# A change to a kernel

A Trainium2 kernel in Tile for eight cores. Each change is traced through the code before it is run; then its result is given, and at the end why.

## The inputs

From the reference program:

~~~python
D_MODEL = 2048
BATCH = 1
SEQ = 256
DEPTH = 1
DEC_BATCH = 1
DEC_SEQ = 256
PAST_LEN = 128
GRID_W = 64
NA_HEADS = 8
NA_HEAD_DIM = 128
NA_WIN_H = 8
NA_WIN_W = 16
MLA_HEADS = 8
Q_LORA = 512
KV_LORA = 512
NOPE_DIM = 128
ROPE_DIM = 64
V_DIM = 128
ROPE_BASE = 10000.0
Q_BLOCK = 128
N_EXPERTS = 16
EC_CAPACITY = 2
EXPERT_FF = 1024
EPS = 1e-6
NA_WIDTH = NA_HEADS * NA_HEAD_DIM
MLA_WIDTH = MLA_HEADS * V_DIM
MIX_WIDTH = NA_WIDTH + MLA_WIDTH
QK_DIM = NOPE_DIM + ROPE_DIM
P_TOTAL = 3 * NA_WIDTH + Q_LORA + KV_LORA + ROPE_DIM
SPLITS = (NA_WIDTH, 2 * NA_WIDTH, 3 * NA_WIDTH, 3 * NA_WIDTH + Q_LORA, 3 * NA_WIDTH + Q_LORA + KV_LORA)
kernel_name = 'hymba_na_mla_expert_choice_encoder'
_drawn_inputs = setup_float32
def setup_float32(seed: int = 0) -> dict:
    key = jax.random.key(0)
    ks = jax.random.split(key, 24)
    f32 = jnp.float32
    L = DEPTH
    def nrm(k, shape, fan_in):
        return jax.random.normal(k, shape, f32) * (fan_in ** -0.5)
    def gain(k, shape):
        return 1.0 + 0.05 * jax.random.normal(k, shape, f32)
    return {
        'x_prompt': jax.random.normal(ks[0], (BATCH, SEQ, D_MODEL), f32),
        'x_sample': jax.random.normal(ks[1], (DEC_BATCH, DEC_SEQ, D_MODEL), f32),
        'norm1_g': gain(ks[2], (L, D_MODEL)),
        'w_in': nrm(ks[3], (L, D_MODEL, P_TOTAL), D_MODEL),
        'na_q_norm': gain(ks[4], (L, NA_HEAD_DIM)),
        'na_k_norm': gain(ks[5], (L, NA_HEAD_DIM)),
        'na_rpb': 0.02 * jax.random.normal(ks[6], (L, NA_HEADS, 2 * NA_WIN_H - 1, 2 * NA_WIN_W - 1), f32),
        'q_a_norm': gain(ks[7], (L, Q_LORA)),
        'w_q_up': nrm(ks[8], (L, Q_LORA, MLA_HEADS * QK_DIM), Q_LORA),
        'kv_a_norm': gain(ks[9], (L, KV_LORA)),
        'w_kv_up': nrm(ks[10], (L, KV_LORA, MLA_HEADS * (NOPE_DIM + V_DIM)), KV_LORA),
        'mla_qn_norm': gain(ks[11], (L, NOPE_DIM)),
        'mla_qr_norm': gain(ks[12], (L, ROPE_DIM)),
        'mla_kn_norm': gain(ks[13], (L, NOPE_DIM)),
        'mla_kr_norm': gain(ks[14], (L, ROPE_DIM)),
        'na_out_norm': gain(ks[15], (L, NA_WIDTH)),
        'mla_out_norm': gain(ks[16], (L, MLA_WIDTH)),
        'w_out': nrm(ks[17], (L, MIX_WIDTH, D_MODEL), MIX_WIDTH),
        'norm2_g': gain(ks[18], (L, D_MODEL)),
        'w_router': nrm(ks[19], (L, D_MODEL, N_EXPERTS), D_MODEL),
        'w_gate': nrm(ks[20], (L, N_EXPERTS, D_MODEL, EXPERT_FF), D_MODEL),
        'w_up': nrm(ks[21], (L, N_EXPERTS, D_MODEL, EXPERT_FF), D_MODEL),
        'w_down': nrm(ks[22], (L, N_EXPERTS, EXPERT_FF, D_MODEL), EXPERT_FF),
    }
def setup_float32(seed=0):
    import zlib
    import numpy as np
    out = dict(_drawn_inputs(seed))
    spreads = {}
    factors = {'na_rpb': 3.702,
     'mla_qr_norm': 3.684,
     'mla_kr_norm': 3.103,
     'mla_qn_norm': 4.958,
     'mla_kn_norm': 4.629,
     'norm2_g': 2.785}
    for name, (base, spread) in spreads.items():
        noise = np.random.default_rng([zlib.crc32(name.encode()), seed]).standard_normal(out[name].shape)
        drawn = base * np.exp(spread * noise) if base else spread * noise
        out[name] = __import__('jax').numpy.asarray(drawn.astype(out[name].dtype))
    for name, factor in factors.items():
        out[name] = (out[name] * factor).astype(out[name].dtype)
    return out
def setup_inputs():
    return {k: jnp.asarray(v).astype(jnp.bfloat16) for k, v in setup_float32(0).items()}
~~~

## The kernel

This version passes the check below. Parts that the changes do not touch are left out, as marked.

~~~python
import numpy as np
from concourse import bass, mybir
CORES = ("core_a", "core_b", "hbm")
F32 = mybir.dt.float32
BF = mybir.dt.bfloat16
F16 = mybir.dt.float16
ACT = mybir.ActivationFunctionType
ALU = mybir.AluOpType
# ... lines 9 to 16 stand in the diff
        "q_a_norm": (None, ("core_b", "hbm")),
        "kv_a_norm": (None, ("core_b", "hbm")),
        "w_q_up": (None, None, CORES),
        "w_kv_up": (None, None, CORES),
        "na_out_norm": (None, CORES),
        "mla_out_norm": (None, CORES),
        "w_out": (None, None, CORES),
        "w_gate": (None, CORES, None, None),
        "w_up": (None, CORES, None, None),
        "w_down": (None, CORES, None, None),
    }
def _tables():
    i = np.arange(256)
    inv = (1.0 / (np.float32(10000.0) ** (np.arange(16, dtype=np.float32) / np.float32(16)))).astype(np.float32)
    ar = (i // 64).astype(np.float32)[:, None] * inv
    ac = (i % 64).astype(np.float32)[:, None] * inv
    tab = np.zeros((128, 256), np.float32)
    for d in range(64):
        a = ar if d < 32 else ac
        j = d % 16
        tab[d] = np.cos(a[:, j])
        tab[64 + d] = np.sin(a[:, j]) * (-1.0 if d % 32 < 16 else 1.0)
# ... lines 39 to 41 left out
    slot = (np.arange(128) % 32 + 1).astype(np.float32)[:, None]
# ... lines 43 to 50 left out
def kernel(tc, ins, outs):
    nc = tc.nc
    pid = nc.partition_id()
    tab, eye, dup, rsum, slot, erep = _tables()
    erep_t = erep
    iota = np.tile(np.arange(1, 33, dtype=np.float32)[None], (128, 1))
    half8 = np.zeros((128, 2), np.float32)
    half8[:4, 0] = 1 / 512.0
    half8[4:8, 1] = 1 / 512.0
    d_eye = nc.inline_tensor(eye, name="c_eye")
    cst = np.concatenate([tab, dup, rsum, slot, iota, half8], axis=1)
    d_cst = nc.inline_tensor(np.ascontiguousarray(cst), name="c_cst")
    d_erep = nc.inline_tensor(erep_t, name="c_erep")
    own = np.zeros((8, 128, 72), np.float32)
    for c in range(8):
        own[c, :, 0] = float(c >= 4)
        own[c, :, 1:65] = tab[:, (c % 4) * 64:(c % 4) * 64 + 64]
        for sx in range(2):
            for e in range(2):
                own[c, sx * 32 + 2 * c + e, 65 + sx * 2 + e] = 1.0
    d_own = nc.inline_tensor(own.reshape(8 * 128, 72), name="c_own")
# ... lines 72 to 86 stand in the diff
            S.activation(out=out, in_=in_, func=ACT.Ln, scale=scale, bias=bias)
# ... lines 88 to 97 stand in the diff
        S.dma_start(out=gr[0:16], in_=ins["norm1_g"][0].rearrange("(k p) -> k p", p=128))
        G.dma_start(out=eyef[:], in_=d_eye[:, :])
        nc.sync.dma_start(out=wl[:], in_=win[:, :, bass.ds(pid * 128 + 3072, 128)])
        for s, k in enumerate(("x_prompt", "x_sample")):
            xv = ins[k][0].rearrange("(t p) d -> p t d", p=128)
            for t in range(2):
                nc.sync.dma_start(out=x[:, 2 * s + t], in_=xv[:, t])
        eyeb = sb.tile([128, 128], BF, name="eyeb")
        V.tensor_copy(out=eyeb[:], in_=eyef[:])
        eyeh = sb.tile([128, 128], F16, name="eyeh")
        V.tensor_copy(out=eyeh[:], in_=eyef[:])
        S.dma_start(out=gr[40:41], in_=ins["q_a_norm"][0:1, :])
        S.dma_start(out=gr[41:42], in_=ins["kv_a_norm"][0:1, :])
        owt = sb.tile([128, 72], F32, name="owt")
        G.dma_start(out=owt[:], in_=d_own[bass.ds(pid * 128, 128), :])
        cstt = sb.tile([128, 435], F32, name="cstt")
        G.dma_start(out=cstt[:], in_=d_cst[:, :])
        flg, tabo = owt[:, 0:1], owt[:, 1:65]
        esel = owt[0:48, 65:69].rearrange("p (s e) -> p s e", s=2)
        tabt, dupt, rsumt = cstt[:, 0:256], cstt[:, 256:384], cstt[:, 384:400]
        slott, iotat, half8t = cstt[:, 400:401], cstt[:, 401:433], cstt[0:8, 433:435]
        nc.sync.dma_start(out=wpe[:], in_=win[:, :, 4096:4160])
        for i in range(3):
            nc.sync.dma_start(out=wqkv[:, i], in_=win[:, :, bass.ds(pid * 128 + 1024 * i, 128)])
        for r, n in ((32, "na_q_norm"), (33, "na_k_norm"), (34, "mla_qn_norm"), (35, "mla_kn_norm"),
                     (38, "na_out_norm"), (39, "mla_out_norm")):
            G.dma_start(out=gr[r:r + 1], in_=ins[n][0:1, :])
        for r, n in ((36, "mla_qr_norm"), (37, "mla_kr_norm")):
            G.dma_start(out=gr[r:r + 1, 0:64], in_=ins[n][0:1, :])
            src = ins[n][0:1, :].rearrange("o (a b c) -> o a b c", a=2, b=2)
            dst = gr[r:r + 1, 64:128].rearrange("o (a b c) -> o a b c", a=2, b=2)
# ... lines 129 to 139 stand in the diff
        V.memset(onesb[:], 1.0)
        onesf = sb.tile([128, 128], F32, name="onesf")
        V.memset(onesf[:], 1.0)
        chunks = []
        wge = [ins["w_gate"][0, e].rearrange("(k p) f -> p k f", p=128) for e in range(2)]
        wue = [ins["w_up"][0, e].rearrange("(k p) f -> p k f", p=128) for e in range(2)]
        wde = [ins["w_down"][0, e].rearrange("(k p) f -> p k f", p=128) for e in range(2)]
        order = [(src[e][:, kq * 2:kq * 2 + 2]) for kq in range(8) for src in (wge, wue) for e in range(2)]
# ... lines 148 to 162 stand in the diff
        T.transpose(p[:], gr[0:16], eyeb[:16, :16])
# ... lines 164 to 179 stand in the diff
                for kk in range(8):
                    T.transpose(p[:, kk], x[:, t, (k + kk) * 128:(k + kk + 1) * 128], eyeb[:])
                if k == 0 and t < 3:
                    S.copy(out=xT[:, k:k + 8, t * 128:(t + 1) * 128], in_=p[:])
                else:
# ... lines 185 to 191 stand in the diff
        for w in (lhi, llo):
            for k in range(16):
                mm(lat_ps[:], lhsT=w[:, k], rhs=xT[:, k], start=n == 0, stop=n == 31)
                n += 1
        p = ps((128, 48), BF)
        T.transpose(p[:], gr[:], eyeb[:48, :48])
        V.tensor_copy(out=gc[:], in_=p[:])
        gl = sb.tile([128, 1], F32, name="gl")
        V.tensor_tensor(out=gl[:], in0=gc[:, 41:42], in1=gc[:, 40:41], op=ALU.subtract)
        V.scalar_tensor_tensor(out=gl[:], in0=gl[:], scalar=flg, in1=gc[:, 40:41], op0=ALU.mult, op1=ALU.add)
        tq = sb.tile([128, 256], F32, name="tq")
        V.tensor_scalar(out=tq[:], in0=tabt, scalar1=gc[:, 36:37], scalar2=None, op0=ALU.mult)
# ... lines 204 to 214 stand in the diff
        for t in (phi, plo):
            tv = t[:].rearrange("p k (h a b c) -> p k h a b c", h=2, a=2, b=2)
            for b in range(2):
                for a in range(2):
                    G.tensor_copy(out=tv[:, :, 1, a, b], in_=tv[:, :, 0, a, 1 - b])
        gw = wqkv[:].bitcast(F16)
        for i in range(3):
            G.tensor_tensor(out=gw[:, i], in0=wqkv[:, i], in1=g1b, op=ALU.mult)
        ms1 = sb.tile([128, 4], F32, name="ms1")
        V.tensor_scalar(out=ms1[:], in0=ssq[:], scalar1=1.0 / 2048, scalar2=EPS, op0=ALU.mult, op1=ALU.add)
        r1 = sb.tile([128, 4], F32, name="r1")
        rsq(r1[:], ms1[:])
# ... lines 227 to 249 stand in the diff
        for w in (phi, plo):
            for k in range(16):
                mm(kp[:], lhsT=w[:, k], rhs=xTo[:, k], start=n == 0, stop=n == 31)
                n += 1
        kpt = wk.tile([128, 64], F32, name="kpt", tag="s1")
        V.tensor_tensor(out=kpt[:], in0=kp[:], in1=tk[:], op=ALU.mult)
        kps = wk.tile([64, 64], F32, name="kps", tag="s2")
        S.activation(out=kps[:], in_=kp[0:64], func=ACT.Square, scale=0.125)
        kd = ps((128, 64))
        mm(kd[:], lhsT=dupt, rhs=kpt[:], start=True, stop=True)
        km = ps((128, 64))
        mm(km[:], lhsT=onesf[0:64, :], rhs=kps[:], start=True, stop=False)
        mm(km[:], lhsT=onesb[0:1, :], rhs=eps1o[:], start=False, stop=True)
# ... lines 263 to 285 stand in the diff
            nc.scalar.dma_start(out=bias[(rq % 2) * 64:(rq % 2) * 64 + 64, rq // 2], in_=src)
        for h in range(2):
            b = bias[h * 64:h * 64 + 64].rearrange("p q r c -> p (q r) c")
            G.affine_select(out=b[:, :, 0:48], in_=b[:, :, 0:48], pattern=[[0, 8], [1, 48]], compare_op=ALU.is_ge,
                            fill=-1e30, base=8, channel_multiplier=-1)
# ... lines 291 to 302 stand in the diff
            return rr
        qk = []
        for i in range(2):
# ... lines 306 to 315 stand in the diff
                mm(pv[:, t], lhsT=xT[:, k, t * 128:(t + 1) * 128], rhs=gw[:, 2, k], start=k == 0, stop=k == 15)
        for t in range(4):
            S.activation(out=vna[:, t], in_=pv[:, t], func=ACT.Copy, scale=r1[:, t:t + 1])
# ... lines 319 to 333 stand in the diff
                        S.activation(out=e[:], in_=sc[:], func=ACT.Exp, bias=nm[:], accum_out=sm[:])
                    else:
                        V.tensor_reduce(out=nm[:], in_=sp[:], axis=AX.X, op=ALU.max, negate=True)
                        V.tensor_scalar(out=nm[:], in0=nm[:], scalar1=scale, scalar2=None, op0=ALU.mult)
                        S.activation(out=e[:], in_=sp[:], func=ACT.Exp, bias=nm[:], scale=scale, accum_out=sm[:])
                    V.reciprocal(out=sm[:], in_=sm[:])
                    V.tensor_scalar(out=e[:], in0=e[:], scalar1=sm[:], scalar2=None, op0=ALU.mult)
                    tp = ps((128, 2, 128), F16)
                    for kt in range(2):
                        T.transpose(tp[:, kt], e[:, kt * 128:(kt + 1) * 128], eyeh[:])
                    V.tensor_copy(out=pT[:, :, q], in_=tp[:])
# ... lines 345 to 366 stand in the diff
        wr2 = sb.tile([128, 2, 16], F32, name="wr2")
        V.tensor_tensor(out=wr2[:], in0=wr[:], in1=g2o[:].unsqueeze(2).to_broadcast([128, 2, 16]), op=ALU.mult)
# ... lines 369 to 375 stand in the diff
        mm(Dk[:], lhsT=onesb[0:1, 0:1], rhs=eps1[:], start=False, stop=True)
        epsk = sb.tile([1, 512], BF, name="epsk")
        V.tensor_scalar(out=epsk[:], in0=Dk[:], scalar1=EPS, scalar2=None, op0=ALU.mult)
        Dv = ps((128, 4))
        for t in range(4):
            mm(Dv[:, t:t + 1], lhsT=lss[:, t * 128:(t + 1) * 128], rhs=half8t[:, 1:2], start=True, stop=True)
# ... lines 382 to 388 stand in the diff
            for a in range(2):
                G.tensor_copy(out=wv[:, :, 1, a, b], in_=wv[:, :, 0, a, 1 - b])
        def up(out, wts, base):
            n = 0
            for k in range(4):
                for h in range(2):
                    mm(out, lhsT=wts(k), rhs=lall[:, base + k, h * 512:(h + 1) * 512], start=n == 0, stop=n == 7)
# ... lines 396 to 402 stand in the diff
        up(kn[:], lambda k: wkv[:, k, 0:128], 4)
        normed(kn, gc[:, 35:36], knT, F32, onesf, 128 ** -0.5, epsk)
# ... lines 405 to 418 stand in the diff
            for k in range(4):
                for h in range(2):
                    mm(pv[:, t], lhsT=lall[:, 4 + k, h * 512 + t * 128:h * 512 + (t + 1) * 128], rhs=wkv[:, k, 128:256],
                       start=n == 0, stop=n == 7)
                    n += 1
        for t in range(4):
            S.activation(out=vm[:, t], in_=pv[:, t], func=ACT.Copy, scale=rkv[:, t:t + 1])
        def score_mla(sp, s, q):
            t = 2 * s + q
            mm(sp[:], lhsT=qnT[:, t * 128:(t + 1) * 128], rhs=knT[:, s * 256:(s + 1) * 256], start=True, stop=False)
            mm(sp[:], lhsT=qpT[:, t * 128:(t + 1) * 128], rhs=kpT[:, s * 256:(s + 1) * 256], start=False, stop=True)
        attention(score_mla, vm, False, 192 ** -0.5, gc[:, 39:40], omla[:], oss[:, 1])
        with tc.collective(replica_groups=GROUPS, shared_outs=[oall[0], oall[1], ossall[:]], sems=3) as cc:
            i0 = cc.remote_dma_broadcast_einops(oall[0], ona[:], remote_sem=cc.sems[0], repeat="R p f -> S p R f")
            i1 = cc.remote_dma_broadcast_einops(ossall[:].rearrange("p a f -> p (a f)"), oss[:].rearrange("p a f -> p (a f)"),
                                                remote_sem=cc.sems[1], repeat="R p f -> S (R p) f")
            i2 = cc.remote_dma_broadcast_einops(oall[1], omla[:], remote_sem=cc.sems[2], repeat="R p f -> S p R f")
# ... lines 436 to 451 stand in the diff
            r = rnt[:, i]
# ... lines 453 to 460 stand in the diff
                a = ps()
# ... lines 462 to 471 stand in the diff
        lp = ps((16, 512))
# ... lines 473 to 494 stand in the diff
            i2 = cc.remote_dma_broadcast_einops(hall[:], hown[:].rearrange("p a f -> p (a f)"), remote_sem=cc.sems[2], repeat="R p f -> S p R f")
            cc.wait_inc(cc.sems[0], i0, acquire=[lpall[:]])
            cc.wait_inc(cc.sems[1], i1, acquire=[hsall[:]])
            cc.wait_inc(cc.sems[2], i2, acquire=[hall[:]])
        lg_ps = ps((128, 4, 17))
        for t in range(4):
            sl = slice(t * 128, (t + 1) * 128)
            mm(lg_ps[:, t, 0:16], lhsT=lpall[:, sl], rhs=rsumt, start=True, stop=True)
            mm(lg_ps[:, t, 16:17], lhsT=hsall[:, sl], rhs=onesf[0:8, 0:1], start=True, stop=True)
        r2 = sb.tile([128, 4], F32, name="r2")
        V.tensor_scalar(out=r2[:], in0=lg_ps[:, :, 16], scalar1=1.0 / 2048, scalar2=EPS, op0=ALU.mult, op1=ALU.add)
        rsq(r2[:], r2[:])
        aff = sb.tile([128, 4, 16], F32, name="aff")
        V.tensor_tensor(out=aff[:], in0=lg_ps[:, :, 0:16], in1=r2[:].unsqueeze(2).to_broadcast([128, 4, 16]), op=ALU.mult)
# ... lines 509 to 516 stand in the diff
        at_ps = ps((48, 256))
# ... lines 518 to 537 stand in the diff
        V.tensor_copy(out=posb[:], in_=posf[:])
        ow_ps = ps((128, 4, 4))
        for t in range(4):
            s, q = t // 2, t % 2
            sl = slice(q * 128, (q + 1) * 128)
            mm(ow_ps[:, t, 0:2], lhsT=posf[:, sl], rhs=esel[:, s], start=True, stop=True)
# ... lines 544 to 555 stand in the diff
        V.tensor_copy(out=rg[:, :, 1:3], in_=ow[:, :, 2:4])
        sl_ps = ps((128, 3))
        for t in range(4):
            mm(sl_ps[:], lhsT=sf[:, t].rearrange("p e s j -> p (e s j)"), rhs=rg[:, t], start=t == 0, stop=t == 3)
        slv = sb.tile([128, 2], F32, name="slv")
# ... lines 561 to 567 stand in the diff
                k = k4 * 4 + kk
                for s in range(2):
                    for q in range(2):
                        t = 2 * s + q
                        o = t * 256 + (k % 2) * 128
                        mm(p[:, kk].rearrange("p (e s j) -> p e s j", e=2, s=2)[:, :, s], lhsT=hall[:, k // 2, o:o + 128], rhs=sbf[:, t, :, s],
                           start=q == 0, stop=q == 1)
# ... lines 575 to 582 stand in the diff
                    k = kq * 2 + kk
                    for nh in range(2):
# ... lines 585 to 597 stand in the diff
                T.transpose(p[:, kk], hid[:, (k4 * 4 + kk) * 128:(k4 * 4 + kk + 1) * 128], eyeb[:])
            V.tensor_copy(out=hidT[:, k4 * 4:k4 * 4 + 4], in_=p[:])
        dn = [ps() for _ in range(4)]
        for k in range(8):
            ch = stream[32 + k * 2:34 + k * 2]
            for n4 in range(4):
# ... lines 604 to 629 stand in the diff
        ov = oall2[:].rearrange("p r (t f) -> p t r f", t=4)
        for t in range(4):
            dst = outs[t // 2][0, (t % 2) * 128:(t % 2) * 128 + 128, :].rearrange("p (r f) -> p r f", r=8)
            (nc.sync if t % 2 else nc.scalar).dma_start(out=dst, in_=ov[:, t])
~~~

## The check

Each version is built for the chip and then run in the instruction-level simulator with its race detector on. The run must end, and the outputs must be finite and agree with the reference within bounds. A version can fail by a data race, a semaphore race, a deadlock, NaN or inf, wrong values, a read of memory that it has not written, or a refusal by the build. The simulator fills memory that was never written with NaN and refuses most reads of bytes that still belong to an earlier tile. Tile gives a tile its slot at its first write; tiles of one tag take their slots in the order in which the code first writes them, while other ready work may be reordered; a deadlock over slots is found when the kernel is built.

## Change 1, to the kernel above

~~~diff
--- before.py
+++ after.py
@@ -9,8 +9,9 @@
 AX = mybir.AxisListType
 EPS = 1e-6
 GROUPS = [list(range(8))]
-NA_BUFS = 15
-NB_BUFS = 6
+KB = 1024
+N_C = 16
+CHUNK_AT = [130 + 4 * i for i in range(N_C)] + [54 + 4 * i for i in range(7)] + [82 + 4 * i for i in range(8)]
 def input_shard_spec():
     return {
         "na_rpb": (None, CORES, None, None),
@@ -72,15 +73,14 @@
     from contextlib import ExitStack
     with ExitStack() as ctx:
         sb = ctx.enter_context(tc.tile_pool(name="sb", bufs=1))
-        ex = ctx.enter_context(tc.tile_pool(name="ex", bufs=1))
-        wk = ctx.enter_context(tc.tile_pool(name="wk", bufs=2))
-        wp = ctx.enter_context(tc.tile_pool(name="wp", bufs=NA_BUFS))
+        ar = ctx.enter_context(tc.tile_pool(name="ar", bufs=1))
+        wk = ctx.enter_context(tc.tile_pool(name="wk", bufs=3))
+        def at(off, shape, dt, name, bufs=1):
+            return ar.tile(shape, dt, name=name, tag=name, offset=int(off * KB), bufs=bufs)
         psp = ctx.enter_context(tc.tile_pool(name="ps", bufs=8, space=bass.MemoryType.PSUM))
         dr = ctx.enter_context(tc.tile_pool(name="dr", bufs=1, space=bass.MemoryType.DRAM))
         def ps(shape=(128, 512), dt=F32, name="ps"):
             return psp.tile(list(shape), dt, name=name, tag="ps")
-        early_stack = ExitStack()
-        er = early_stack.enter_context(tc.tile_pool(name="er", bufs=1))
         V, S, G, T = nc.vector, nc.scalar, nc.gpsimd, nc.tensor
         mm = T.matmul
         def rsq(out, in_, scale=1.0, bias=0.0):
@@ -88,10 +88,10 @@
             S.activation(out=out, in_=out, func=ACT.Exp, scale=-0.5)
         S.preload_act_table_set("natural_log_exp_and_others")
         win = ins["w_in"][0].rearrange("(k p) n -> p k n", p=128)
-        wl = er.tile([128, 16, 128], BF, name="wl", tag="wa")
-        wpe = er.tile([128, 16, 64], BF, name="wpe")
-        wqkv = er.tile([128, 3, 16, 128], BF, name="wqkv")
-        x = er.tile([128, 4, 2048], BF, name="x", tag="xl")
+        wl = at(54, [128, 16, 128], BF, "wl")
+        wpe = at(74, [128, 16, 64], BF, "wpe")
+        wqkv = at(34, [128, 3, 16, 128], BF, "wqkv")
+        x = at(16, [128, 4, 2048], BF, "x")
         eyef = sb.tile([128, 128], F32, name="eyef")
         gr = sb.tile([48, 128], BF, name="gr")
         V.memset(gr[:], 0.0)
@@ -129,11 +129,11 @@
             for b in range(2):
                 G.dma_start(out=dst[:, :, b], in_=src[:, :, 1 - b])
         G.dma_start(out=gr[16:32], in_=ins["norm2_g"][0].rearrange("(k p) -> k p", p=128))
-        wq = er.tile([128, 4, 192], BF, name="wq")
+        wq = at(82, [128, 4, 192], BF, "wq")
         nc.sync.dma_start(out=wq[:], in_=ins["w_q_up"][0].rearrange("(k p) n -> p k n", p=128))
-        wkv = er.tile([128, 4, 256], BF, name="wkv")
+        wkv = at(83.5, [128, 4, 256], BF, "wkv")
         nc.sync.dma_start(out=wkv[:], in_=ins["w_kv_up"][0].rearrange("(k p) n -> p k n", p=128))
-        wo = sb.tile([128, 16, 256], BF, name="wo")
+        wo = at(46, [128, 16, 256], BF, "wo")
         wr = sb.tile([128, 2, 16], BF, name="wr")
         g2o = sb.tile([128, 2], BF, name="g2o")
         onesb = sb.tile([128, 128], BF, name="onesb")
@@ -148,15 +148,17 @@
         order += [wde[e][:, kq:kq + 1] for kq in range(8) for e in range(2)]
         stream = []
         prev = []
-        def push(pool, n):
-            for _ in range(n):
+        def push(count):
+            for _ in range(count):
                 src = order[len(stream)]
-                t = pool.tile([128, 2048], BF, name="wch", tag="wch")
+                n = len(stream)
+                t = ar.tile([128, 2048], BF, name="wch", tag="wch%d" % n, offset=CHUNK_AT[n % len(CHUNK_AT)] * KB)
                 i = nc.sync.dma_start(out=t[:].rearrange("p (k f) -> p k f", f=src.shape[2]), in_=src)
-                if len(prev) >= 3:
-                    tc.add_manual_dep(i.ins, prev[-3].ins.name, mybir.DependencyInfo(mybir.DependencyClass.Sync, mybir.DependencyReason.DATA), reason="pace")
+                if len(prev) >= 2:
+                    tc.add_manual_dep(i.ins, prev[-2].ins.name, mybir.DependencyInfo(mybir.DependencyClass.Sync, mybir.DependencyReason.DATA), reason="pace")
                 prev.append(i)
                 stream.append(t)
+        push(N_C)
         gc = sb.tile([128, 48], F32, name="gc")
         g1c = sb.tile([128, 16], F32, name="g1c")
         p = ps((128, 16), BF)
@@ -164,16 +166,16 @@
         V.tensor_copy(out=g1c[:], in_=p[:])
         g1b = g1c[:].unsqueeze(2).to_broadcast([128, 16, 128])
         lhi = wl
-        llo = er.tile([128, 16, 128], BF, name="llo", tag="wb")
+        llo = at(58, [128, 16, 128], BF, "llo")
         for k in range(0, 16, 4):
             ks = slice(k, k + 4)
-            lf = wk.tile([128, 4, 128], F32, name="lf", tag="f5")
+            lf = at(114, [128, 4, 128], F32, "f5", 2)
             V.tensor_tensor(out=lf[:], in0=wl[:, ks], in1=g1b[:, ks], op=ALU.mult)
             S.copy(out=lhi[:, ks], in_=lf[:])
             V.tensor_tensor(out=llo[:, ks], in0=lf[:], in1=lhi[:, ks], op=ALU.subtract)
         ssq = sb.tile([128, 4], F32, name="ssq")
-        junk = er.tile([128, 2048], BF, name="junk", tag="junk")
-        xT = ex.tile([128, 16, 512], BF, name="xT", tag="big")
+        junk = at(70, [128, 2048], BF, "junk")
+        xT = at(0, [128, 16, 512], BF, "xT")
         for t in range(4):
             for k in range(0, 16, 8):
                 p = ps((128, 8, 128), BF)
@@ -185,7 +187,7 @@
                     V.tensor_copy(out=xT[:, k:k + 8, t * 128:(t + 1) * 128], in_=p[:])
         for t in range(4):
             S.activation(out=junk[:], in_=x[:, t], func=ACT.Square, accum_out=ssq[:, t:t + 1])
-        payf = er.tile([128, 576], F32, name="payf")
+        payf = at(78, [128, 576], F32, "payf")
         pay = payf[:, 0:512].bitcast(BF)
         lat_ps = ps()
         n = 0
@@ -204,11 +206,11 @@
         tk = sb.tile([128, 64], F32, name="tk")
         V.tensor_scalar(out=tk[:], in0=tabo, scalar1=gc[:, 37:38], scalar2=None, op0=ALU.mult)
         g1b6 = g1c[:].unsqueeze(2).to_broadcast([128, 16, 64])
-        phi = er.tile([128, 16, 128], BF, name="phi")
-        plo = er.tile([128, 16, 128], BF, name="plo")
+        phi = at(62, [128, 16, 128], BF, "phi")
+        plo = at(66, [128, 16, 128], BF, "plo")
         for k in range(0, 16, 8):
             ks = slice(k, k + 8)
-            pf = wk.tile([128, 8, 64], F32, name="pf", tag="f5")
+            pf = at(114, [128, 8, 64], F32, "f5", 2)
             V.tensor_tensor(out=pf[:], in0=wpe[:, ks], in1=g1b6[:, ks], op=ALU.mult)
             S.copy(out=phi[:, ks, 0:64], in_=pf[:])
             V.tensor_tensor(out=plo[:, ks, 0:64], in0=pf[:], in1=phi[:, ks, 0:64], op=ALU.subtract)
@@ -227,23 +229,23 @@
         p = ps((1, 512))
         for t in range(4):
             mm(p[:, t * 128:(t + 1) * 128], lhsT=ms1[:, t:t + 1], rhs=eyef[:], start=True, stop=True)
-        eps1 = sb.tile([1, 512], BF, name="eps1")
+        eps1 = at(111.5, [1, 512], BF, "eps1")
         V.tensor_scalar(out=eps1[:], in0=p[:], scalar1=EPS, scalar2=None, op0=ALU.mult)
         xres = sb.tile([128, 2, 512], BF, name="xres")
         V.tensor_copy(out=xres[:], in_=xT[:, bass.ds(pid * 2, 2), :])
-        xTo = er.tile([128, 16, 64], BF, name="xTo")
+        xTo = at(76, [128, 16, 64], BF, "xTo")
         V.tensor_copy(out=xTo[:], in_=xT[:, :, bass.ds(pid * 64, 64)])
         eps1o = sb.tile([1, 64], BF, name="eps1o")
         V.tensor_copy(out=eps1o[:], in_=eps1[:, bass.ds(pid * 64, 64)])
-        lg = wk.tile([128, 512], F32, name="lg", tag="f5")
+        lg = at(114, [128, 512], F32, "f5", 2)
         V.tensor_scalar(out=lg[:], in0=lat_ps[:], scalar1=gl[:], scalar2=None, op0=ALU.mult)
-        lsq = wk.tile([128, 512], BF, name="lsq", tag="b5")
+        lsq = at(118, [128, 512], BF, "b5", 2)
         S.activation(out=lsq[:], in_=lat_ps[:], func=ACT.Square)
         V.tensor_copy(out=pay[:, 0:512], in_=lg[:])
         V.tensor_tensor(out=pay[:, 512:1024], in0=lg[:], in1=pay[:, 0:512], op=ALU.subtract)
         p = ps((1, 512))
         mm(p[:], lhsT=onesb[:, 0:1], rhs=lsq[:], start=True, stop=True)
-        pay2 = ex.tile([1, 512], F32, name="pay2")
+        pay2 = at(109.5, [1, 512], F32, "pay2")
         V.tensor_copy(out=pay2[:], in_=p[:])
         kp = ps((128, 64))
         n = 0
@@ -263,23 +265,23 @@
         kr = wk.tile([128, 64], F32, name="kr", tag="s3")
         rsq(kr[:], km[:])
         V.tensor_tensor(out=payf[:, 512:576], in0=kd[:], in1=kr[:], op=ALU.mult)
-        lallf = er.tile([128, 8, 576], F32, name="lall", tag="xl")
+        lallf = at(16, [128, 8, 576], F32, "lall")
         lall = lallf[:, :, 0:512].bitcast(BF)
-        lss = ex.tile([8, 512], F32, name="lss")
+        lss = at(107.5, [8, 512], F32, "lss")
         with tc.collective(replica_groups=GROUPS, shared_outs=[lallf[:], lss[:]], sems=2) as cc:
             i1 = cc.remote_dma_broadcast_einops(lss[:], pay2[:], remote_sem=cc.sems[0], repeat="R p f -> S (R p) f")
             i2 = cc.remote_dma_broadcast_einops(lallf[:], payf[:], remote_sem=cc.sems[1], repeat="R p f -> S p R f")
             cc.wait_inc(cc.sems[0], i1, acquire=[lss[:]])
             cc.wait_inc(cc.sems[1], i2, acquire=[lallf[:]])
-        push(wp, NA_BUFS)
-        rp = er.tile([64, 15, 128], BF, name="rp", tag="junk")
+        push(7)
+        rp = at(70, [64, 15, 128], BF, "rp")
         V.memset(rp[:], 0.0)
-        rpbb = er.tile([64, 15, 31], BF, name="rpbb")
+        rpbb = at(91.5, [64, 15, 31], BF, "rpbb")
         nc.scalar.dma_start(out=rpbb[:], in_=ins["na_rpb"][0].rearrange("o a b -> o (a b)").to_broadcast([64, 465]).rearrange("o (a b) -> o a b", b=31))
         V.tensor_copy(out=rp[:, :, 48:79], in_=rpbb[:])
         dscr = dr.tile([64 * 1920], BF, name="dscr")
         nc.scalar.dma_start(out=dscr[:].rearrange("(a b) -> a b", a=64), in_=rp[:].rearrange("p a b -> p (a b)"))
-        bias = er.tile([128, 2, 4, 64], BF, name="bias")
+        bias = at(90.5, [128, 2, 4, 64], BF, "bias")
         for rq in range(4):
             base = (7 - rq) * 128 + 63
             src = bass.AP(tensor=dscr[:].tensor, offset=dscr[:].offset + base, ap=[[1919, 64], [128, 4], [1, 64]])
@@ -291,12 +293,12 @@
             G.affine_select(out=b[:, :, 16:64], in_=b[:, :, 16:64], pattern=[[0, 8], [-1, 48]], compare_op=ALU.is_ge,
                             fill=-1e30, base=7 - 16, channel_multiplier=1)
         def normed(raw, gain, out, sqdt, ones, scale, epsrow, K=128, M=128):
-            sq = wk.tile([K, 512], sqdt, name="sq", tag="sq" + str(sqdt))
+            sq = at(92.5 if sqdt == BF else 94.5, [K, 512], sqdt, "sqb" if sqdt == BF else "sqf", 2)
             S.activation(out=sq[:], in_=raw[0:K], func=ACT.Square, scale=scale)
             m = ps((M, 512))
             mm(m[:], lhsT=ones[0:K, 0:M], rhs=sq[:], start=True, stop=False)
             mm(m[:], lhsT=onesb[0:1, 0:M], rhs=epsrow[:], start=False, stop=True)
-            rr = wk.tile([M, 512], F32, name="rr", tag="rr")
+            rr = at(98.5, [M, 512], F32, "rr", 2)
             rsq(rr[:], m[:])
             if gain is not None:
                 V.scalar_tensor_tensor(out=out, in0=raw[:], scalar=gain, in1=rr[:], op0=ALU.mult, op1=ALU.mult)
@@ -306,10 +308,10 @@
             raw = ps()
             for k in range(16):
                 mm(raw[:], lhsT=gw[:, i, k], rhs=xT[:, k], start=k == 0, stop=k == 15)
-            o = er.tile([128, 512], F16, name="qkna%d" % i)
+            o = at(87.5 + i, [128, 512], F16, "qkna%d" % i)
             normed(raw, gc[:, 32 + i:33 + i], o[:], BF, onesb, 128 ** -0.5, eps1)
             qk.append(o)
-        vna = er.tile([128, 4, 128], F16, name="vna")
+        vna = at(89.5, [128, 4, 128], F16, "vna")
         pv = ps((128, 4, 128))
         for t in range(4):
             for k in range(16):
@@ -319,15 +321,15 @@
         def attention(score, vt, biased, scale, gcol, o_sb, ssrow):
             op = ps()
             for s in range(2):
-                pT = wk.tile([128, 2, 2, 128], F16, name="pT", tag="pT")
+                pT = at(104.5, [128, 2, 2, 128], F16, "pT", 2)
                 for q in range(2):
                     sp = ps((128, 256))
                     score(sp, s, q)
                     nm = wk.tile([128, 1], F32, name="nm", tag="nm")
-                    e = wk.tile([128, 256], F16, name="e", tag="e")
+                    e = at(106.5, [128, 256], F16, "e", 2)
                     sm = wk.tile([128, 1], F32, name="sm", tag="sm")
                     if biased:
-                        sc = wk.tile([128, 256], F32, name="sc", tag="sc")
+                        sc = at(102.5, [128, 256], F32, "sc", 2)
                         V.scalar_tensor_tensor(out=sc[:], in0=sp[:], scalar=scale, in1=bias[:, q].rearrange("p r c -> p (r c)"),
                                                op0=ALU.mult, op1=ALU.add)
                         V.tensor_reduce(out=nm[:], in_=sc[:], axis=AX.X, op=ALU.max, negate=True)
@@ -345,22 +347,22 @@
                 for kt in range(2):
                     mm(op[:, s * 256:(s + 1) * 256], lhsT=vt[:, 2 * s + kt], rhs=pT[:, kt].rearrange("p a b -> p (a b)"),
                        start=kt == 0, stop=kt == 1)
-            sq = wk.tile([128, 512], BF, name="osq", tag="b5")
+            sq = at(118, [128, 512], BF, "b5", 2)
             S.activation(out=sq[:], in_=op[:], func=ACT.Square)
             V.tensor_scalar(out=o_sb, in0=op[:], scalar1=gcol, scalar2=None, op0=ALU.mult)
             p = ps((1, 512))
             mm(p[:], lhsT=onesb[:, 0:1], rhs=sq[:], start=True, stop=True)
             V.tensor_copy(out=ssrow, in_=p[:])
-        ona = ex.tile([128, 512], F16, name="ona")
-        omla = ex.tile([128, 512], F16, name="omla")
-        oss = ex.tile([1, 2, 512], F32, name="oss")
+        ona = at(120, [128, 512], F16, "ona")
+        omla = at(121, [128, 512], F16, "omla")
+        oss = at(122, [1, 2, 512], F32, "oss")
         def score_na(sp, s, q):
             t = 2 * s + q
             mm(sp[:], lhsT=qk[0][:, t * 128:(t + 1) * 128], rhs=qk[1][:, s * 256:(s + 1) * 256], start=True, stop=True)
         attention(score_na, vna, True, 128 ** -0.5, gc[:, 38:39], ona[:], oss[:, 0])
-        oallt = ex.tile([128, 2, 8, 512], F16, name="oallt", tag="big")
+        oallt = at(0, [128, 2, 8, 512], F16, "oallt")
         oall = [oallt[:, 0], oallt[:, 1]]
-        ossall = ex.tile([8, 2, 512], F32, name="ossall")
+        ossall = at(126, [8, 2, 512], F32, "ossall")
         nc.sync.dma_start(out=wo[:], in_=ins["w_out"][0].rearrange("(k p) n -> p k n", p=128))
         G.dma_start(out=wr[:], in_=ins["w_router"][0, bass.ds(pid * 256, 256), :].rearrange("(h p) e -> p h e", p=128))
         G.dma_start(out=g2o[:], in_=ins["norm2_g"][0, bass.ds(pid * 256, 256)].rearrange("(h p) -> p h", p=128))
@@ -369,7 +371,7 @@
         Dq = ps((1, 512))
         mm(Dq[:], lhsT=half8t[:, 0:1], rhs=lss[:], start=True, stop=False)
         mm(Dq[:], lhsT=onesb[0:1, 0:1], rhs=eps1[:], start=False, stop=True)
-        epsq = sb.tile([1, 512], BF, name="epsq")
+        epsq = at(112.5, [1, 512], BF, "epsq")
         V.tensor_scalar(out=epsq[:], in0=Dq[:], scalar1=EPS, scalar2=None, op0=ALU.mult)
         Dk = ps((1, 512))
         mm(Dk[:], lhsT=half8t[:, 1:2], rhs=lss[:], start=True, stop=False)
@@ -382,7 +384,7 @@
         rkv = sb.tile([128, 4], F32, name="rkv")
         V.scalar_tensor_tensor(out=rkv[:], in0=ms1[:], scalar=EPS, in1=Dv[:], op0=ALU.mult, op1=ALU.add)
         rsq(rkv[:], rkv[:])
-        wqp = er.tile([128, 4, 128], BF, name="wqp")
+        wqp = at(85.5, [128, 4, 128], BF, "wqp")
         G.tensor_copy(out=wqp[:, :, 0:64], in_=wq[:, :, 128:192])
         wv = wqp[:].rearrange("p k (h a b c) -> p k h a b c", h=2, a=2, b=2)
         for b in range(2):
@@ -396,7 +398,7 @@
                     n += 1
         qn = ps()
         up(qn[:], lambda k: wq[:, k, 0:128], 0)
-        qkT = er.tile([128, 2, 512], F32, name="qkT", tag="wa")
+        qkT = at(34, [128, 2, 512], F32, "qkT")
         qnT, knT = qkT[:, 0], qkT[:, 1]
         normed(qn, gc[:, 34:35], qnT, F32, onesf, 128 ** -0.5, epsq)
         kn = ps()
@@ -405,14 +407,14 @@
         qp = ps()
         up(qp[:], lambda k: wqp[:, k], 0)
         qpr = normed(qp, None, None, F32, onesf, 0.125, epsq, K=64)
-        qpt = wk.tile([128, 512], F32, name="qpt", tag="f5")
+        qpt = at(114, [128, 512], F32, "f5", 2)
         V.tensor_tensor(out=qpt[:].rearrange("p (s i) -> p s i", s=2), in0=qp[:].rearrange("p (s i) -> p s i", s=2),
                         in1=tq[:].unsqueeze(1).to_broadcast([128, 2, 256]), op=ALU.mult)
-        qkP = er.tile([128, 2, 512], F32, name="qkP", tag="wb")
+        qkP = at(38, [128, 2, 512], F32, "qkP")
         qpT, kpT = qkP[:, 0], qkP[:, 1]
         V.tensor_tensor(out=qpT, in0=qpt[:], in1=qpr[:], op=ALU.mult)
         V.tensor_copy(out=kpT.rearrange("p (r i) -> p r i", r=8), in_=lallf[:, :, 512:576])
-        vm = er.tile([128, 4, 128], F16, name="vm")
+        vm = at(86.5, [128, 4, 128], F16, "vm")
         pv = ps((128, 4, 128))
         for t in range(4):
             n = 0
@@ -436,16 +438,13 @@
             cc.wait_inc(cc.sems[0], i0, acquire=[oall[0]])
             cc.wait_inc(cc.sems[1], i1, acquire=[ossall[:]])
             cc.wait_inc(cc.sems[2], i2, acquire=[oall[1]])
-        early_stack.close()
-        late = ctx.enter_context(tc.tile_pool(name="late", bufs=1, reuse_waits="tile"))
-        wpb = ctx.enter_context(tc.tile_pool(name="wpb", bufs=NB_BUFS, reuse_waits="tile"))
-        push(wpb, NB_BUFS)
-        erept = late.tile([48, 2048], BF, name="erept")
+        push(8)
+        erept = at(50, [48, 2048], BF, "erept")
         G.dma_start(out=erept[:], in_=d_erep[0:48, :])
         c8 = sb.tile([8, 128], F32, name="c8")
         V.memset(c8[:], 1.0 / 1024)
         rn = []
-        rnt = late.tile([128, 2, 512], F32, name="rnt", tag="l4b")
+        rnt = at(16, [128, 2, 512], F32, "rnt")
         for i in range(2):
             m = ps()
             mm(m[:], lhsT=c8[:], rhs=ossall[:, i], start=True, stop=True)
@@ -453,8 +452,8 @@
             V.tensor_scalar(out=r, in0=m[:], scalar1=EPS, scalar2=None, op0=ALU.add)
             rsq(r, r)
             rn.append(r)
-        hT = late.tile([128, 2, 512], F32, name="hT", tag="l4a")
-        hTb = late.tile([128, 2, 512], BF, name="hTb", tag="l2a")
+        hT = at(20, [128, 2, 512], F32, "hT")
+        hTb = at(24, [128, 2, 512], BF, "hTb")
         for h in range(2):
             ab = []
             for i in range(2):
@@ -462,10 +461,10 @@
                 for k in range(8):
                     mm(a[:], lhsT=wo[:, i * 8 + k, h * 128:(h + 1) * 128], rhs=oall[i][:, k], start=k == 0, stop=k == 7)
                 ab.append(a)
-            t1 = wk.tile([128, 512], F32, name="t1", tag="f5")
+            t1 = at(114, [128, 512], F32, "f5", 2)
             V.tensor_tensor(out=t1[:], in0=ab[0][:], in1=rn[0], op=ALU.mult)
             V.tensor_tensor(out=t1[:], in0=t1[:], in1=xres[:, h], op=ALU.add)
-            t2 = wk.tile([128, 512], F32, name="t2", tag="f5")
+            t2 = at(114, [128, 512], F32, "f5", 2)
             V.tensor_tensor(out=t2[:], in0=ab[1][:], in1=rn[1], op=ALU.mult)
             V.tensor_tensor(out=hT[:, h], in0=t1[:], in1=t2[:], op=ALU.add)
             S.copy(out=hTb[:, h], in_=hT[:, h])
@@ -473,22 +472,22 @@
         hs = ps((1, 512))
         for h in range(2):
             mm(lp[:], lhsT=wr2[:, h], rhs=hT[:, h], start=h == 0, stop=h == 1)
-            hsq = wk.tile([128, 512], BF, name="hsq", tag="b5")
+            hsq = at(118, [128, 512], BF, "b5", 2)
             S.activation(out=hsq[:], in_=hT[:, h], func=ACT.Square)
             mm(hs[:], lhsT=onesb[:, 0:1], rhs=hsq[:], start=h == 0, stop=h == 1)
-        lpay = late.tile([16, 512], F32, name="lpay")
+        lpay = at(28, [16, 512], F32, "lpay")
         V.tensor_copy(out=lpay[:], in_=lp[:])
-        hpay = late.tile([1, 512], F32, name="hpay")
+        hpay = at(30, [1, 512], F32, "hpay")
         V.tensor_copy(out=hpay[:], in_=hs[:])
-        hown = late.tile([128, 4, 256], BF, name="hown")
+        hown = at(26, [128, 4, 256], BF, "hown")
         hp = ps((128, 4, 256), BF)
         for t in range(4):
             for h in range(2):
                 T.transpose(hp[:, t, h * 128:(h + 1) * 128], hTb[:, h, t * 128:(t + 1) * 128], eyeb[:])
         S.copy(out=hown[:], in_=hp[:])
-        lpall = late.tile([128, 512], F32, name="lpall")
-        hsall = late.tile([8, 512], F32, name="hsall")
-        hall = ex.tile([128, 8, 1024], BF, name="hall", tag="big")
+        lpall = at(32, [128, 512], F32, "lpall")
+        hsall = at(42, [8, 512], F32, "hsall")
+        hall = at(0, [128, 8, 1024], BF, "hall")
         with tc.collective(replica_groups=GROUPS, shared_outs=[lpall[:], hsall[:], hall[:]], sems=3) as cc:
             i0 = cc.remote_dma_broadcast_einops(lpall[:], lpay[:], remote_sem=cc.sems[0], repeat="R p f -> S (R p) f")
             i1 = cc.remote_dma_broadcast_einops(hsall[:], hpay[:], remote_sem=cc.sems[1], repeat="R p f -> S (R p) f")
@@ -509,8 +508,9 @@
         mx = sb.tile([128, 4], F32, name="mx")
         V.tensor_reduce(out=mx[:], in_=aff[:], axis=AX.X, op=ALU.max)
         V.tensor_tensor(out=aff[:], in0=aff[:], in1=mx[:].unsqueeze(2).to_broadcast([128, 4, 16]), op=ALU.subtract)
-        S.activation(out=aff[:], in_=aff[:], func=ACT.Exp)
-        S.preload_act_table_set("silu_and_others")
+        last_exp = S.activation(out=aff[:], in_=aff[:], func=ACT.Exp)
+        pre = S.preload_act_table_set("silu_and_others")
+        tc.add_manual_dep(pre.ins, last_exp.ins.name, mybir.DependencyInfo(mybir.DependencyClass.NoSync, mybir.DependencyReason.DATA), reason="order")
         V.tensor_reduce(out=mx[:], in_=aff[:], axis=AX.X, op=ALU.add)
         V.reciprocal(out=mx[:], in_=mx[:])
         V.tensor_tensor(out=aff[:], in0=aff[:], in1=mx[:].unsqueeze(2).to_broadcast([128, 4, 16]), op=ALU.mult)
@@ -518,20 +518,20 @@
         for t in range(4):
             s, q = t // 2, t % 2
             mm(at_ps[s * 32:s * 32 + 16, q * 128:(q + 1) * 128], lhsT=aff[:, t], rhs=eyef[:], start=True, stop=True)
-        affT = sb.tile([48, 256], F32, name="affT")
+        affT = at(34, [48, 256], F32, "affT")
         V.memset(affT[:], 0.0)
         for s in range(2):
             V.tensor_copy(out=affT[s * 32:s * 32 + 16], in_=at_ps[s * 32:s * 32 + 16])
-        work = sb.tile([48, 256], F32, name="work")
+        work = at(35, [48, 256], F32, "work")
         cur = affT
         m8 = sb.tile([48, 8], F32, name="m8")
         for it in range(4):
             V.max(out=m8[:], in_=cur[:])
             V.match_replace(out=work[:], in_to_replace=m8[:], in_values=cur[:], imm_value=-1.0)
             cur = work
-        mask = sb.tile([48, 256], F32, name="mask")
+        mask = at(36, [48, 256], F32, "mask")
         V.tensor_scalar(out=mask[:], in0=work[:], scalar1=-1.0, scalar2=None, op0=ALU.is_equal)
-        posf = sb.tile([48, 256], F32, name="posf")
+        posf = at(37, [48, 256], F32, "posf")
         V.tensor_tensor_scan(out=posf[:], data0=mask[:], data1=mask[:], initial=0.0, op0=ALU.add, op1=ALU.bypass)
         V.tensor_tensor(out=posf[:], in0=posf[:], in1=mask[:], op=ALU.mult)
         posb = sb.tile([48, 256], BF, name="posb")
@@ -544,12 +544,12 @@
             mm(ow_ps[:, t, 2:4], lhsT=affT[:, sl], rhs=esel[:, s], start=True, stop=True)
         ow = sb.tile([128, 4, 4], F32, name="ow")
         V.tensor_copy(out=ow[:], in_=ow_ps[:])
-        sf = late.tile([128, 4, 2, 2, 32], F32, name="sf")
+        sf = at(28, [128, 4, 2, 2, 32], F32, "sf")
         V.memset(sf[:], 0.0)
         for t in range(4):
             for el in range(2):
                 V.tensor_scalar(out=sf[:, t, el, t // 2], in0=iotat, scalar1=ow[:, t, el:el + 1], scalar2=None, op0=ALU.is_equal)
-        sbf = late.tile([128, 4, 2, 2, 32], BF, name="sbf")
+        sbf = at(30, [128, 4, 2, 2, 32], BF, "sbf")
         V.tensor_copy(out=sbf[:], in_=sf[:])
         rg = sb.tile([128, 4, 3], F32, name="rg")
         V.tensor_copy(out=rg[:, :, 0], in_=r2[:])
@@ -561,7 +561,7 @@
         V.tensor_copy(out=slv[:, 0:1], in_=sl_ps[:, 0:1])
         V.tensor_copy(out=slv[0:64, 1:2], in_=sl_ps[0:64, 1:2])
         V.tensor_copy(out=slv[64:128, 1:2], in_=sl_ps[64:128, 2:3])
-        xeT = late.tile([128, 16, 128], BF, name="xeT")
+        xeT = at(46, [128, 16, 128], BF, "xeT")
         for k4 in range(4):
             p = ps((128, 4, 128))
             for kk in range(4):
@@ -575,8 +575,9 @@
             V.tensor_tensor(out=xeT[:, k4 * 4:k4 * 4 + 4], in0=p[:],
                             in1=gc[:, 16 + k4 * 4:20 + k4 * 4].unsqueeze(2).to_broadcast([128, 4, 128]), op=ALU.mult)
         gu = [[ps() for _ in range(2)] for _ in range(2)]
-        push(wp, len(order) - len(stream))
         for kq in range(8):
+            if kq >= 1:
+                push(min(4, len(order) - len(stream)))
             for m in range(2):
                 ch = stream[kq * 4 + m * 2:kq * 4 + m * 2 + 2]
                 for kk in range(2):
@@ -585,13 +586,13 @@
                         for e in range(2):
                             mm(gu[m][nh][e * 64:(e + 1) * 64], lhsT=xeT[:, k, e * 64:(e + 1) * 64],
                                rhs=ch[e][:, kk * 1024 + nh * 512:kk * 1024 + (nh + 1) * 512], start=k == 0, stop=k == 15)
-        hid = late.tile([128, 1024], BF, name="hid", tag="l2a")
+        hid = at(24, [128, 1024], BF, "hid")
         for nh in range(2):
-            sg = wk.tile([128, 512], F32, name="sg", tag="f5")
+            sg = at(114, [128, 512], F32, "f5", 2)
             S.activation(out=sg[:], in_=gu[0][nh][:], func=ACT.Silu, scale=slv[:, 0:1])
             V.scalar_tensor_tensor(out=hid[:, nh * 512:(nh + 1) * 512], in0=gu[1][nh][:], scalar=slv[:, 0:1], in1=sg[:],
                                    op0=ALU.mult, op1=ALU.mult)
-        hidT = late.tile([128, 8, 128], BF, name="hidT")
+        hidT = at(42, [128, 8, 128], BF, "hidT")
         for k4 in range(2):
             p = ps((128, 4, 128), BF)
             for kk in range(4):
@@ -604,26 +605,26 @@
                 for e in range(2):
                     mm(dn[n4][e * 64:(e + 1) * 64], lhsT=hidT[:, k, e * 64:(e + 1) * 64],
                        rhs=ch[e][:, n4 * 512:(n4 + 1) * 512], start=k == 0, stop=k == 7)
-        ye = late.tile([128, 8, 256], BF, name="ye", tag="l4a")
+        ye = at(20, [128, 8, 256], BF, "ye")
         for n4 in range(4):
             V.tensor_scalar(out=ye[:, n4 * 2:n4 * 2 + 2].rearrange("p a b -> p (a b)"), in0=dn[n4][:], scalar1=slv[:, 1:2], scalar2=None, op0=ALU.mult)
-        yall = late.tile([128, 8, 256], BF, name="yall", tag="l4b")
+        yall = at(16, [128, 8, 256], BF, "yall")
         with tc.collective(replica_groups=GROUPS, shared_outs=[yall[:]], sems=1) as cc:
             i0 = cc.remote_dma_broadcast_einops(yall[:], ye[:], remote_sem=cc.sems[0], rearrange="R p S f -> S p R f")
             cc.wait_inc(cc.sems[0], i0, acquire=[yall[:]])
-        P = late.tile([128, 8, 2, 256], BF, name="P")
+        P = at(34, [128, 8, 2, 256], BF, "P")
         for R in range(8):
             p = ps((128, 2, 256))
             for s in range(2):
                 mm(p[:, s], lhsT=erept[:, R * 256 + s * 128:R * 256 + (s + 1) * 128], rhs=posb[:], start=True, stop=True)
             V.tensor_scalar(out=P[:, R], in0=p[:], scalar1=slott, scalar2=None, op0=ALU.is_equal)
-        oown = late.tile([128, 4, 256], BF, name="oown")
+        oown = at(44, [128, 4, 256], BF, "oown")
         for t in range(4):
             p = ps((128, 256))
             for R in range(8):
                 mm(p[:], lhsT=P[:, R, t // 2, (t % 2) * 128:(t % 2) * 128 + 128], rhs=yall[:, R], start=R == 0, stop=R == 7)
             V.tensor_tensor(out=oown[:, t], in0=p[:], in1=hown[:, t], op=ALU.add)
-        oall2 = ex.tile([128, 8, 1024], BF, name="oall2", tag="big")
+        oall2 = at(0, [128, 8, 1024], BF, "oall2")
         with tc.collective(replica_groups=GROUPS, shared_outs=[oall2[:]], sems=1) as cc:
             i0 = cc.remote_dma_broadcast_einops(oall2[:], oown[:].rearrange("p a f -> p (a f)"), remote_sem=cc.sems[0], repeat="R p f -> S p R f")
             cc.wait_inc(cc.sems[0], i0, acquire=[oall2[:]])
~~~

### Trace

1. Hunks in order.
- Constants: `CHUNK_AT` has 16 + 7 + 8 = 31 offsets.
- Pools: `ex`, `er`, `wp`, `wpb` and `late` go. `ar` arrives with fixed offsets through `at()`. `wk` gets bufs=3.
- Weights, x, `wq`, `wkv`, `wo`: fixed places.
- `push(count)`: tags `wch0`..`wch47`, pace distance 2, first `push(N_C)` early.
- `llo`, `f5`, `junk`, `xT`, `payf`, `phi`, `plo`, `eps1`, `xTo`, `b5`, `pay2`, `lall`, `lss`: fixed places.
- `push(7)` after the first collective, then `rp`, `rpbb`, `bias`.
- Attention scratch, outputs, `epsq`, `wqp`, `qkT`, `qkP`, `vm`: fixed places.
- `early_stack.close()` goes. `push(8)` and the late tiles go to fixed places.
- `preload_act_table_set` gets a NoSync edge.
- The remaining pushes move into the `kq` loop. `ye`, `yall`, `P`, `oown`, `oall2`: fixed places.

2. Space. `ar` ends at its chunk 15: 190 + 4 = 194 KiB = 198656 bytes. `sb` now holds, padded to 32 bytes:
- eyef 512, gr/eyeb/eyeh 768, owt 288, cstt 1760, wr and g2o 96, onesb 256, onesf 512: 4192.
- gc 192, g1c 64, gl 32, tq 1024, tk 256, ssq/ms1/r1 96, eps1o 128, xres 2048, rkv 32, wr2 128, epsk 1024: 5024, running total 9216.
- c8 512, r2 32, aff 256, mx 32, m8 32, posb 512, ow 64, rg 64, slv 32: 1536, total 10752.

`wk` holds s1, s2, s3 at 256 each and nm, sm at 32: 832 × 3 = 2496. The sum is 211904. The Trainium skill's SBUF page gives about 208 KiB usable, so about 1,000 bytes remain. No refusal follows from the sum.

3. Chunk count. `order` has 32 gate/up entries and 16 down entries, 48. Pushes before the loop: 16 + 7 + 8 = 31. In the loop, kq=1..4 push 4 each (47), kq=5 pushes 1 (48), then 0. At kq=0 chunks 0–3 are read, all present. At kq=7 chunks 28–31 are read; 31 was pushed at kq=1. The down loop reads `stream[32 + k * 2:34 + k * 2]`, up to 47, all present. Indices are sound.

4. Reuse in the loop. Chunk 31 goes to `CHUNK_AT[0]` = 130, where chunk 0 was read at kq=0, before `push` at kq=1. Chunks 31–34 replace 0–3. At kq=5 chunk 47 is index 16, offset 54, where chunk 16 was read at kq=4. Every replaced chunk has its reads earlier in the code, so these waits end.

5. Early map, KiB: xT 0–16, x 16–32, wqkv 34–46, wo 46–54, wl 54–58, llo 58–62, phi 62–66, plo 66–70, junk 70–74, wpe 74–76, xTo 76–78, payf 78–80.25, wq 82–83.5, wkv to 85.5, wqp to 86.5, vm to 87.5, qkna to 89.5, vna to 90.5, bias to 91.5, rpbb within 92.5, sqb to 94.5, sqf to 98.5, rr to 102.5, sc to 104.5, pT to 106.5, e to 107.5, lss to 109.5, pay2 to 111.5, eps1 to 112.5, epsq to 113.5, f5 114–118, b5 118–120. `lallf` is 8·576·4 = 18432 bytes, 16–34, ending exactly where `wqkv` starts. Among live early tiles no overlap shows.

6. `push(7)`: chunks 16–22 lie at 54, 58, 62, 66, 70, 74, 78. Do their old tenants end before them in the code?
- 16 on `wl`, 17 on `llo`: last read by the latent matmuls, before.
- 18 on `phi`, 19 on `plo`, 21 on `wpe` and `xTo`: last read by the `kp` group, before.
- 20 on `junk`: squares, before.
- 22 on `payf`: sent by the first collective, before.

Old tenants are clear.

7. Does a new tenant enter this range while the chunks live? The next lines are `rp = at(70, [64, 15, 128], BF, "rp")` and `V.memset(rp[:], 0.0)`. `rp` spans 15·128·2 = 3840 bytes, 70–73.75 KiB, inside chunk 20's 70–74. In the base, `rp` shared tag `junk` in `er` and chunk 20 lived in `wpb`, which opened only after `early_stack.close()`, so the two never met while live. Now they do.

8. Follow it. Chunk 20 = `order[20]`: kq=5, m=0, e=0. Its reader is `ch = stream[kq * 4 + m * 2:...]` at kq=5, whose matmuls need `lhsT=xeT[:, k, ...]`. `xeT` needs `hall`, hence the second output collective, hence `oall[0]` = gathered `ona`, hence `attention(score_na, vna, True, ...)`, hence `bias[:, q]`, hence the `src` DMA from `dscr`, hence `rp`. With chunk 20 placed first, as the code writes it, `rp` waits for the release of chunk 20 and chunk 20's last reader waits for `rp`. That is a cycle over space.

9. Could `rp` take its bytes first? Tags differ, so the one-tag order does not bind them. Chunk 20 is paced behind chunk 18, which needs `phi` released, while the `rp` memset only needs `junk` released. A scheduler that claims by readiness could let `rp` go first, and chunk 20 would then wait only for the DMA to `dscr`. So step 8 is certain only where claims on overlapping offsets follow the code.

10. Under claims by readiness, are other places safe? `sf = at(28, ...)` with `V.memset(sf[:], 0.0)` has no data input. Its 28–30 lies in `x` and later in `lall` (16–34). After `x` is last read and before `lall` arrives, that memset is ready. If it claims there, `lall` waits for `sf`, whose last reader stands downstream of `lall`: another cycle. `V.memset(affT[:], 0.0)` at 34–35 is alike with `qkT` at 34–38, once `wqkv` is released. So readiness rescues `rp` but exposes these; no printed line adds an edge for them.

11. `push(8)`: chunks 23–30 at 82–114 cover `wq` through `epsq`. By code order all these tenants have their last reads in MLA attention or before. `eps1` and `epsq` are read by `Dk` and `normed`, also before. `f5`, `b5` and `ona` start at 114 and above, clear. These eight close in code order.

12. Late tiles: `erept` 50–54 and `xeT` 46–50 follow `wo`'s last matmul. `hown` 26–28 is read by `oown` and nobody overlaps it: `hTb` 24–26, `sf` from 28. `P` is 8192 bytes, 34–42, after `affT`, `work`, `mask`, `posf`; `hidT` 42–44 follows `hsall`, and `oown` is 44–46. `yall` 16–20 follows `rnt`, `ye` 20–24 follows `hT`. All sound.

13. `pre` after `last_exp` with NoSync: both on ScalarE, whose queue the Trainium skill calls strict FIFO. `pre` takes no tile and the edge only puts it behind `last_exp`, so here it adds no cycle. All operands keep their engine, memory and dtype. `f5` shared by `[128, 8, 64]` and `[128, 4, 128]` F32 is 2048 bytes each way.

14. Weighing. Met first is chunk 20 against `rp` at 70 KiB: a live weight chunk holds bytes needed by a tile on the path to its own reader. Step 10 gives cycles if claims are freer. A scheduler order threading both is conceivable but nothing printed forces it. The forecast is a deadlock over slots found at the build.

Verdict before the run: it deadlocks (chance of passing: 20 in 100).

### Result

The version deadlocked.

~~~text
concourse.bass_interp.DeadlockException: Deadlock detected!
Tile erept_921 (needed by I-922, InstDMACopy from kernel.py::443) is waiting for a slot of tag 'erept' (without tag= or offset=, a tile's tag is its name) of pool 'ar' (bufs=1); live tiles on the bytes of that tag's free slots: wo_161.
Tile rp_471 (needed by I-472, InstMemset from kernel.py::278) is waiting for a slot of tag 'rp' (without tag= or offset=, a tile's tag is its name) of pool 'ar' (bufs=1); live tiles on the bytes of that tag's free slots: wch_465.
Tile wch_905 (needed by I-906, InstDMACopy from kernel.py::156) is waiting for a slot of tag 'wch23' of pool 'ar' (bufs=1); live tiles on the bytes of that tag's free slots: wkv_159, wq_157, wqp_721.
If tiles on the same bytes must be live at the same time, give one of them other bytes, for example with offset= or a larger ring window.
Core 0, ins I-475, InstTensorCopy from kernel.py::281 deadlocked waiting for instruction I-472, InstMemset from kernel.py::278 to complete in instruction I-475
Core 0, ins I-477, InstDMACopy from kernel.py::283 deadlocked waiting for instruction I-475, InstTensorCopy from kernel.py::281 to complete in instruction I-477
Core 0, ins I-477, InstDMACopy from kernel.py::283 deadlocked waiting for instruction I-472, InstMemset from kernel.py::278 to complete in instruction I-477
Core 0, ins I-479, InstDMACopy from kernel.py::288 deadlocked waiting for instruction I-477, InstDMACopy from kernel.py::283 to complete in instruction I-479
Core 0, ins I-480, InstDMACopy from kernel.py::288 deadlocked waiting for instruction I-477, InstDMACopy from kernel.py::283 to complete in instruction I-480
Core 0, ins I-483, InstTensorScalarAffineSelect from kernel.py::291 deadlocked waiting for instruction I-481, InstDMACopy from kernel.py::288 to complete in instruction I-483
[cut]
~~~

## Trying a fix

Steps 7 and 8 found this fault: `rp_471`, needed by I-472, waits behind `wch_465` on chunk 20's bytes. The waits of `erept_921` on `wo_161` and `wch_905` on `wq_157`, `wkv_159` and `wqp_721` follow from it. `rp` needs bytes free during the prefetch.

~~~diff
--- before.py
+++ after.py
@@ -275,5 +275,5 @@
             cc.wait_inc(cc.sems[1], i2, acquire=[lallf[:]])
         push(7)
-        rp = at(70, [64, 15, 128], BF, "rp")
+        rp = at(46, [64, 15, 128], BF, "rp")
         V.memset(rp[:], 0.0)
         rpbb = at(91.5, [64, 15, 31], BF, "rpbb")
~~~

At 46 to 49.75 KiB `rp` meets only `wo`, whose first write comes after the first attention, and the later `xeT`. `wo` waits merely for the DMA into `dscr`, so chunk 20 no longer stands before its own reader. The end of `ar` stays at 194 KiB. The other overlaps found on the map run from finished tiles to later ones; a hidden race around the collectives' reused bytes is the remaining risk, and a small one. Chance of passing: 86 in 100.

The patched version passed the check.

The run confirms that moving `rp` off chunk 20's bytes lets the version build and pass; the patched version was not run on a chip. The patch cures the fault and keeps every fixed place but this one. It gives up one freedom: `wo`'s load now waits until `rp` has been read into `dscr`. The 126–130 KiB of `ossall`, first written later, would also hold `rp`; that place is untried. The sentence before the run that the other overlaps run from finished tiles to later ones is too wide: `erept` is first written before the matmuls that read `wo`, so it waits for tiles still in use, and that wait ends because none of those matmuls needs `erept`.

## Why change 1 failed

The deciding rule comes from Tile: of tiles placed by offset that overlap, the first writes keep program order even under different tags, and each waits for the last use of the tiles written earlier on its bytes. In the base kernel `rp` took the tag `junk` in `er` while chunk 20 lived in `wpb`, opened only after `early_stack.close()`, which kept them apart.

On a chip. The build stops while the instructions are being ordered, so no program exists and nothing reaches a chip.

The trace in hindsight. The forecast was right, and by the right cause. Steps 7 and 8 decided it. The sums of step 2 recount to 211904 bytes, about 1,000 below the limit, and the counts 31 and 48 hold. Step 12 is false for `erept`: its DMA stands before the matmuls that read `wo`; only `xeT` follows them. That wait is no part of the cycle, since nothing between `rp` and chunk 20's readers needs `erept`. Step 6 errs on `wpe`, whose last read is the `pf` multiply and not the `kp` group, but that too stands before `push(7)`. Steps 9 and 10 rested on a guess about the scheduler, and it was wrong: overlapping tiles placed by offset keep the code's order of first writes, so `rp` could not claim before chunk 20, nor could `sf` claim before `lall` or `affT` before `qkT`. The patched version leaves those lines alone and passes.

To carry over. When tagged pools are replaced by fixed offsets, list for each long-lived prefetch tile every tile first written after it on the same bytes, and check whether the prefetch's last reader depends on that later tile.
